# A change to a kernel

A Trainium2 kernel in Tile for eight cores. Each change is traced through the code before it is run; then its result is given, and at the end why.

## The reference

~~~python
import math
import jax, jax.numpy as jnp
from jax import lax
import numpy as np
D_MODEL = 1024
BATCH = 1
SEQ = 512
DEPTH = 1
N_MIXERS = 2
N_META = 16
N_HEADS = 16
HEAD_DIM = D_MODEL // N_HEADS
N_IDX_HEADS = 8
IDX_DIM = 64
TOPK_MAX = 256
Q_BLOCK = 128
REL_BUCKETS = 32
REL_MAX_DIST = 128
CONV_WIDTH = 31
D_FF = -(-8 * D_MODEL // (3 * 256)) * 256
LN_EPS = 1e-5
DEEPNORM_ALPHA = (2 * DEPTH) ** 0.25
DEEPNORM_BETA = (8 * DEPTH) ** -0.25
N_ATTN_LAYERS = (DEPTH + N_MIXERS - 1) // N_MIXERS
N_CONV_LAYERS = DEPTH // N_MIXERS
ATTN_W = N_HEADS * HEAD_DIM
SPLITS = [ATTN_W, 2 * ATTN_W, 3 * ATTN_W,
          3 * ATTN_W + N_IDX_HEADS * IDX_DIM,
          3 * ATTN_W + N_IDX_HEADS * IDX_DIM + IDX_DIM]
IN_W = SPLITS[-1] + N_IDX_HEADS
kernel_name = "hybrid_dsa_conformer_deepnorm"
def layer_norm(x, g, b):
    xf = x.astype(jnp.float32)
    mu = jnp.mean(xf, axis=-1, keepdims=True)
    var = jnp.mean(jnp.square(xf - mu), axis=-1, keepdims=True)
    return ((xf - mu) * lax.rsqrt(var + LN_EPS)).astype(x.dtype) * g + b
def t5_bucket(dist):
    max_exact = REL_BUCKETS // 2
    d = jnp.maximum(dist, 1).astype(jnp.float32)
    large = max_exact + (jnp.log(d / max_exact) / math.log(REL_MAX_DIST / max_exact)
                         * (REL_BUCKETS - max_exact)).astype(jnp.int32)
    large = jnp.minimum(large, REL_BUCKETS - 1)
    return jnp.where(dist < max_exact, dist, large)
def dsa_attention(h, w_in, w_o, rel_bias, k_top):
    B, T, _ = h.shape
    proj = h @ w_in
    q, k, v, qi, ki, wi = jnp.split(proj, SPLITS, axis=-1)
    q = q.reshape(B, T, N_HEADS, HEAD_DIM)
    k = k.reshape(B, T, N_HEADS, HEAD_DIM)
    v = v.reshape(B, T, N_HEADS, HEAD_DIM)
    qi = qi.reshape(B, T, N_IDX_HEADS, IDX_DIM)
    wi = wi * (N_IDX_HEADS ** -0.5 * IDX_DIM ** -0.5)
    n_blk = -(-T // Q_BLOCK)
    pad = n_blk * Q_BLOCK - T
    padq = lambda a: jnp.pad(a, [(0, 0), (0, pad)] + [(0, 0)] * (a.ndim - 2))
    q_p, qi_p, wi_p = padq(q), padq(qi), padq(wi)
    key_pos = jnp.arange(T)
    scale = HEAD_DIM ** -0.5
    gather = jax.vmap(lambda a, idx: a[idx])
    def block(i):
        q0 = i * Q_BLOCK
        qb = lax.dynamic_slice_in_dim(q_p, q0, Q_BLOCK, axis=1)
        qib = lax.dynamic_slice_in_dim(qi_p, q0, Q_BLOCK, axis=1)
        wib = lax.dynamic_slice_in_dim(wi_p, q0, Q_BLOCK, axis=1)
        t = q0 + jnp.arange(Q_BLOCK)
        causal = key_pos[None, :] <= t[:, None]
        idx_logits = jnp.einsum('bqhd,bsd->bqhs', qib, ki)
        score = jnp.einsum('bqhs,bqh->bqs', jax.nn.relu(idx_logits), wib).astype(jnp.float32)
        score = jnp.where(causal[None], score, -jnp.inf)
        top_val, top_idx = lax.top_k(score, k_top)
        valid = jnp.isfinite(top_val)
        k_sel = gather(k, top_idx)
        v_sel = gather(v, top_idx)
        dist = jnp.maximum(t[None, :, None] - top_idx, 0)
        bias = rel_bias[t5_bucket(dist)]
        logits = (jnp.einsum('bqhd,bqkhd->bqhk', qb, k_sel).astype(jnp.float32) * scale
                  + jnp.transpose(bias, (0, 1, 3, 2)).astype(jnp.float32))
        logits = jnp.where(valid[:, :, None, :], logits, -jnp.inf)
        p = jax.nn.softmax(logits, axis=-1).astype(v.dtype)
        return jnp.einsum('bqhk,bqkhd->bqhd', p, v_sel)
    out = lax.map(block, jnp.arange(n_blk))
    out = jnp.transpose(out, (1, 0, 2, 3, 4)).reshape(B, n_blk * Q_BLOCK, ATTN_W)[:, :T]
    return out @ w_o
def conformer_conv(h, w_pw1, b_pw1, w_dw, b_dw, ln_g, ln_b, w_pw2, b_pw2):
    D = h.shape[-1]
    a = h @ w_pw1 + b_pw1
    u = a[..., :D] * jax.nn.sigmoid(a[..., D:])
    y = lax.conv_general_dilated(u, w_dw[:, None, :], window_strides=(1,),
                                 padding=[(CONV_WIDTH - 1, 0)],
                                 dimension_numbers=('NWC', 'WIO', 'NWC'),
                                 feature_group_count=D) + b_dw
    y = jax.nn.silu(layer_norm(y, ln_g, ln_b))
    return y @ w_pw2 + b_pw2
def swiglu(h, w_gate, w_up, w_down):
    return (jax.nn.silu(h @ w_gate) * (h @ w_up)) @ w_down
def setup_float32(seed: int = 0) -> dict:
    key = jax.random.key(0)
    ks = jax.random.split(key, 24)
    nrm = lambda k, shape, s: jax.random.normal(k, shape, jnp.float32) * s
    D = D_MODEL
    col_scale = jnp.ones((IN_W,), jnp.float32).at[2 * ATTN_W:3 * ATTN_W].set(DEEPNORM_BETA)
    return {
        "x": nrm(ks[0], (BATCH, SEQ, D), 1.0),
        "meta_tokens": nrm(ks[1], (N_META, D), 1.0),
        "rel_bias": nrm(ks[2], (REL_BUCKETS, N_HEADS), 0.5),
        "w_in_attn": nrm(ks[3], (N_ATTN_LAYERS, D, IN_W), D ** -0.5) * col_scale,
        "w_o_attn": nrm(ks[4], (N_ATTN_LAYERS, ATTN_W, D), ATTN_W ** -0.5 * DEEPNORM_BETA),
        "w_pw1": nrm(ks[5], (N_CONV_LAYERS, D, 2 * D), D ** -0.5),
        "b_pw1": nrm(ks[6], (N_CONV_LAYERS, 2 * D), 0.02),
        "w_dw": nrm(ks[7], (N_CONV_LAYERS, CONV_WIDTH, D), CONV_WIDTH ** -0.5),
        "b_dw": nrm(ks[8], (N_CONV_LAYERS, D), 0.02),
        "conv_ln_g": 1.0 + nrm(ks[9], (N_CONV_LAYERS, D), 0.02),
        "conv_ln_b": nrm(ks[10], (N_CONV_LAYERS, D), 0.02),
        "w_pw2": nrm(ks[11], (N_CONV_LAYERS, D, D), D ** -0.5 * DEEPNORM_BETA),
        "b_pw2": nrm(ks[12], (N_CONV_LAYERS, D), 0.02),
        "ln1_g": 1.0 + nrm(ks[13], (DEPTH, D), 0.02),
        "ln1_b": nrm(ks[14], (DEPTH, D), 0.02),
        "ffn_w_gate": nrm(ks[15], (DEPTH, D, D_FF), D ** -0.5),
        "ffn_w_up": nrm(ks[16], (DEPTH, D, D_FF), D ** -0.5),
        "ffn_w_down": nrm(ks[17], (DEPTH, D_FF, D), D_FF ** -0.5 * DEEPNORM_BETA),
        "ln2_g": 1.0 + nrm(ks[18], (DEPTH, D), 0.02),
        "ln2_b": nrm(ks[19], (DEPTH, D), 0.02),
    }
def reference_float32(x, meta_tokens, rel_bias, w_in_attn, w_o_attn, w_pw1, b_pw1, w_dw, b_dw,
              conv_ln_g, conv_ln_b, w_pw2, b_pw2, ln1_g, ln1_b, ffn_w_gate, ffn_w_up,
              ffn_w_down, ln2_g, ln2_b):
    B, S, D = x.shape
    k_top = min(TOPK_MAX, S // 4)
    meta = jnp.broadcast_to(meta_tokens[None].astype(x.dtype), (B, N_META, D))
    h = jnp.concatenate([meta, x], axis=1)
    for i in range(DEPTH):
        j = i // N_MIXERS
        if i % N_MIXERS == 0:
            mix = dsa_attention(h, w_in_attn[j], w_o_attn[j], rel_bias, k_top)
        else:
            mix = conformer_conv(h, w_pw1[j], b_pw1[j], w_dw[j], b_dw[j],
                                 conv_ln_g[j], conv_ln_b[j], w_pw2[j], b_pw2[j])
        h = layer_norm(DEEPNORM_ALPHA * h + mix, ln1_g[i], ln1_b[i])
        ffn = swiglu(h, ffn_w_gate[i], ffn_w_up[i], ffn_w_down[i])
        h = layer_norm(DEEPNORM_ALPHA * h + ffn, ln2_g[i], ln2_b[i])
    return h[:, N_META:]
_drawn_inputs = setup_float32
def setup_float32(seed=0):
    import zlib
    import numpy as np
    out = dict(_drawn_inputs(seed))
    spreads = {}
    factors = {'rel_bias': 2.711, 'ln1_b': 2.746, 'ln2_g': 2.907, 'ln2_b': 2.842}
    for name, (base, spread) in spreads.items():
        noise = np.random.default_rng([zlib.crc32(name.encode()), seed]).standard_normal(out[name].shape)
        drawn = base * np.exp(spread * noise) if base else spread * noise
        out[name] = __import__('jax').numpy.asarray(drawn.astype(out[name].dtype))
    for name, factor in factors.items():
        out[name] = (out[name] * factor).astype(out[name].dtype)
    return out
def setup_inputs():
    return {k: jnp.asarray(v).astype(jnp.bfloat16) for k, v in setup_float32(0).items()}
def reference(**inputs):
    out = reference_float32(**{k: v.astype(jnp.float32) for k, v in inputs.items()})
    return jax.tree.map(lambda v: v.astype(jnp.bfloat16), out)
~~~

## The kernel

This version passes the check below. Lines that stand in the diff are not repeated here, as marked.

~~~python
import math
import numpy as np
import ml_dtypes
from concourse import mybir
import concourse.bass as bass
BF = mybir.dt.bfloat16
F32 = mybir.dt.float32
A = mybir.AluOpType
AF = mybir.ActivationFunctionType
X = mybir.AxisListType.X
G = [list(range(8))]
ALPHA = 2 ** 0.25
EPS = 1e-5
RND = 11
NEG = -1e30
# ... lines 16 to 22 stand in the diff
def _bucket(d):
    d = np.asarray(d)
    dd = np.maximum(d, 1).astype(np.float32)
    large = 16 + (np.log(dd / np.float32(16)) / np.float32(math.log(8.0)) * np.float32(16)).astype(np.int32)
    large = np.minimum(large, 31)
    return np.where(d < 16, d, large)
def _consts():
# ... lines 30 to 40 stand in the diff
    BS = (i[:, None] % 32 == i[None] % 32).astype(np.float32)
    M4 = (i[:, None] // 32 == np.arange(4)[None]).astype(np.float32)
    cf = np.concatenate([SW, BS, ep, M4], 1).astype(np.float32)
    caus = np.zeros((8, 128, 264), np.float32)
    oh = np.zeros((32, 1040), np.float32)
    u = np.arange(1040)
    oh[_bucket(np.maximum(527 - u, 0)), u] = 1.0
# ... lines 48 to 54 stand in the diff
SYNC = lambda: mybir.DependencyInfo(mybir.DependencyClass.Sync, mybir.DependencyReason.DATA)
def kernel(tc, ins, outs):
    nc = tc.nc
    cb_np, cf_np, caus_np, oh_np = _consts()
    cb_d = nc.inline_tensor(cb_np, "cb")
    cf_d = nc.inline_tensor(cf_np, "cf")
    caus_d = nc.inline_tensor(caus_np, "caus")
    oh_d = nc.inline_tensor(oh_np, "oh")
    W = ins["w_in_attn"][0]
    def after(inst, dep):
        tc.add_manual_dep(inst.ins, dep.ins.name, SYNC(), reason="dma order")
    with tc.sbuf_pool(name="sb", bufs=1) as sb, tc.sbuf_pool(name="wk", bufs=3) as wk, tc.psum_pool(name="ps", bufs=1) as ps, tc.manual_schedule():
        SL = [ps.tile([128, 1024], F32, name="S%d" % i) for i in range(2)]
        TF = ps.tile([128, 512], F32, name="TF")
        TB = TF[:].bitcast(BF)
        OA = ps.tile([128, 512], F32, name="OA")
        O = ps.tile([128, 512], F32, name="OB")
        Z = ps.tile([128, 512], F32, name="Z")
# ... lines 73 to 82 stand in the diff
        nc.sync.dma_start(out=mt[:], in_=ins["meta_tokens"][:, :])
        rb = sb.tile([32, 16], BF, name="rb")
        nc.sync.dma_start(out=rb[:], in_=ins["rel_bias"][:, :])
        wqi = sb.tile([128, 8, 512], BF, name="wqi", tag="qy")
        for i in range(4):
            nc.sync.dma_start(out=wqi[:, 2 * i:2 * i + 2, :], in_=W[256 * i:256 * i + 256, 3072:3584].rearrange("(k p) f -> p k f", p=128))
        oh = sb.tile([32, 1040], BF, name="oh")
        nc.sync.dma_start(out=oh[:], in_=oh_d[:, :])
        pid = nc.sync.partition_id()
        wkv = sb.tile([128, 3, 8, 128], BF, name="wkv")
        WO = (1024, 0, 2048)
# ... lines 94 to 100 stand in the diff
        nc.gpsimd.memset(qib[:], 0.0)
        def warm(n, out, dep=None, w=512):
            for i in range(n):
                m_ = nc.tensor.matmul(out[:, 0:w], fill[:, 0:128], fill[:, 0:w], start=True, stop=True)
                if i == 0 and dep is not None:
                    after(m_, dep)
        warm(4, Z[:])
        xTo = sb.tile([128, 8, 64], BF, name="xTo")
        for k in range(8):
            nc.tensor.transpose(TB[:, 64 * k:64 * k + 64], xo[:, 128 * k:128 * k + 128], ident[0:64, 0:64])
        nc.vector.tensor_copy(xTo[:].rearrange("p a b -> p (a b)"), TB[:, 0:512])
        warm(1, Z[:])
        pko = O[:, 0:64]
        for k in range(8):
            for b in range(2):
                nc.tensor.matmul(pko[64 * b:64 * b + 64, :], wki[:, k, 0:64], xTo[:, k, :], start=(k == 0), stop=(k == 7))
        kio = sb.tile([128, 64], BF, name="kio")
# ... lines 118 to 130 stand in the diff
        mhalf = sb.tile([128, 1], F32, name="mhalf")
# ... lines 132 to 147 stand in the diff
        M4 = cf[:, 280:284]
        warm(1, Z[:])
        pw = O[:, 64:68]
        for k in range(8):
            for b in range(2):
                nc.tensor.matmul(pw[64 * b:64 * b + 64, :], xTo[:, k, :], wki[:, k, 64 + b:72:2], start=(k == 0), stop=(k == 7))
        wi = sb.tile([128, 4], F32, name="wi")
        nc.vector.tensor_copy(wi[:], pw)
        D = sb.tile([128, 4, 64], BF, name="D")
        for j in range(4):
            nc.vector.tensor_scalar(D[:, j, :], I2, wi[:, j:j + 1], None, A.mult)
        mT = sb.tile([128, 8, 16], BF, name="mT")
        for k in range(8):
            nc.tensor.transpose(TB[:, 512 + 16 * k:528 + 16 * k], mt[:, 128 * k:128 * k + 128], ident[0:16, 0:16])
        nc.scalar.copy(mT[:].rearrange("p a b -> p (a b)"), TB[:, 512:640])
        def qi(k):
            for j in range(4):
                nc.tensor.matmul(SL[j // 2][:, 64 * (j % 2):64 * (j % 2) + 64], wqi[:, k, 128 * j:128 * j + 128], xTo[:, k, :], start=(k == 0 and j % 2 == 0), stop=(k == 7), skip_group_check=True)
        for k in range(4):
            qi(k)
        pkm = O[:, 128:144]
        for k in range(8):
            for b in range(2):
                nc.tensor.matmul(pkm[64 * b:64 * b + 64, :], wki[:, k, 0:64], mT[:, k, :], start=(k == 0), stop=(k == 7))
        nc.scalar.copy(kiT[:, 512:528], pkm)
        for k in range(4, 8):
            qi(k)
        for b in range(2):
            nc.vector.tensor_copy(qib[64 * b:64 * b + 64, 0:2, 64 * b:64 * b + 64], SL[0][64 * b:64 * b + 64, 0:128].rearrange("p (j r) -> p j r", j=2))
            nc.scalar.copy(qib[64 * b:64 * b + 64, 2:4, 64 * b:64 * b + 64], SL[1][64 * b:64 * b + 64, 0:128].rearrange("p (j r) -> p j r", j=2))
        vec = sb.tile([16, 1040], BF, name="vec")
        for o_, a, e in ((Z[:], 0, 512), (TF[:], 512, 1024), (O[:, 320:336], 1024, 1040)):
            nc.tensor.matmul(o_[0:16, :], rb[:], oh[:, a:e], start=True, stop=True)
            nc.scalar.copy(vec[:, a:e], o_[0:16, :])
        rl = sb.tile([128, 4, 528], BF, name="rl")
        psc = OA
        LG = [(SL[0][:, 0:512], SL[0][:, 512:528]), (Z[:], O[:, 256:272]), (SL[1][:, 0:512], SL[1][:, 512:528]), (TF[:], O[:, 288:304])]
        def lg(j):
            for o_, a, e in ((LG[j][0], 0, 512), (LG[j][1], 512, 528)):
                nc.tensor.matmul(o_, qib[:, j, :], kiT[:, a:e], start=True, stop=True)
            if j % 2 == 0:
                nc.vector.tensor_scalar(rl[:, j, :], SL[j // 2][:, 0:528], 0.0, None, A.max)
            else:
                nc.scalar.activation(rl[:, j, 0:512], LG[j][0], AF.Relu)
                nc.scalar.activation(rl[:, j, 512:528], LG[j][1], AF.Relu)
        def scm(j):
            for hf in range(2):
                o_ = psc[64 * hf:64 * hf + 64, :]
                nc.tensor.matmul(o_[:, 0:256], D[:, j, :], rl[:, j, hf:512:2], start=(j == 0), stop=(j == 3), skip_group_check=True)
                nc.tensor.matmul(o_[:, 256:264], D[:, j, :], rl[:, j, 512 + hf:528:2], start=False, stop=(j == 3), skip_group_check=True)
        for j in range(4):
            lg(j)
        scm(0)
        scm(1)
        scm(2)
        scm(3)
        sc = sb.tile([128, 264], F32, name="sc")
        nc.vector.tensor_tensor(sc[:], psc[:, 0:264], caus[:], A.add)
        wa = sb.tile([128, 264], F32, name="wa")
        tk = []
        def top(a, e):
            for r in range(a, e):
                cur = sc if r == 0 else wa
                m8 = L[:, 1 + 8 * r:9 + 8 * r]
                if r > 0:
                    nc.vector.match_replace(wa[:], L[:, 8 * r - 7:8 * r + 1], (sc if r == 1 else wa)[:], -3e38)
# ... lines 214 to 228 stand in the diff
        KV = sb.tile([128, 8, 1040], BF, name="KV")
        KVm = sb.tile([16, 8, 128], BF, name="KVm")
        pK = SL[0]
# ... lines 232 to 265 stand in the diff
            if lag == 0:
                return d_
            if len(chain) >= lag:
                after(d_, chain[-lag])
            else:
# ... lines 271 to 282 stand in the diff
        wu = sb.tile([128, 8, 352], BF, name="wu")
        for w_, nm in ((wg, "ffn_w_gate"), (wu, "ffn_w_up")):
            for i in range(2):
                ld(w_[:, 4 * i:4 * i + 4, :], ins[nm][0][512 * i:512 * i + 512, :].rearrange("(k p) f -> p k f", p=128))
        wd = sb.tile([128, 8, 3, 1024], BF, name="wd")
# ... lines 288 to 392 stand in the diff
                self.st = sb.tile([128, 6], F32, name=nm + "st")
                self.s4 = sb.tile([128, 4, 6], F32, name=nm + "s4")
                self.mv = sb.tile([128, 2], F32, name=nm + "mv")
                self.rstd = sb.tile([128, 1], F32, name=nm + "r")
                self.zg = sb.tile([128, 256], F32, name=nm + "zg")
                nc.tensor.matmul(pm, BS, EPT, start=True, stop=False, skip_group_check=True)
            def stats(self):
                nc.vector.bn_stats(self.st[:], self.z)
                nc.vector.tensor_tensor(self.s4[:], M4.unsqueeze(2).broadcast_to([128, 4, 6]), self.st[:].unsqueeze(1).broadcast_to([128, 4, 6]), A.mult)
                nc.tensor.matmul(self.pm, BS, self.s4[:].rearrange("p a b -> p (a b)"), start=False, stop=True, skip_group_check=True)
            def aggr(self):
                nc.vector.bn_aggr(self.mv[:], self.pm)
                nc.gpsimd.tensor_tensor(self.rstd[:], self.mv[:, 1:2], mhalf[:], A.pow)
                nc.vector.scalar_tensor_tensor(self.zg[:], self.z, self.mv[:, 0:1], self.g, A.subtract, A.mult)
            def fin(self):
                nc.vector.scalar_tensor_tensor(self.out, self.zg[:], self.rstd[:], self.b, A.mult, A.add)
        h1 = sb.tile([128, 2, 256], BF, name="h1")
        hTo = sb.tile([128, 2, 8, 32], BF, name="hTo")
        hT = sb.tile([128, 2, 8, 256], BF, name="hT", tag="xh")
# ... lines 412 to 419 stand in the diff
                nc.tensor.transpose(TH[ch][:, 128 * m:128 * m + 128], h1[:, ch, 128 * m:128 * m + 128], ident)
            c_ = nc.vector.tensor_copy(hTo[:, ch].rearrange("p k r -> p (k r)"), TH[ch])
            send(cc_f, ch, hT[:, ch], hTo[:, ch], "R p k f -> S p k (R f)")
            return c_
        def ffn(ch, ft):
            M = 128 if ft < 2 else 96
            t = GU[ch][ft]
            for w_, lo in ((wg, 0), (wu, 256)):
                for kk in range(8):
                    k = 2 * (kk % 4) + kk // 4
                    nc.tensor.matmul(t[0:M, lo:lo + 256], w_[:, k, 128 * ft:128 * ft + M], hT[:, ch, kk, :], start=(kk == 0), stop=(kk == 7), skip_group_check=True)
            sl = wk.tile([128, 256], BF, name="sl")
            nc.scalar.activation(sl[0:M, :], t[0:M, 0:256], AF.Silu)
            nc.vector.scalar_tensor_tensor(hid[0:M, ch, :, 32 * ft:32 * ft + 32], t[0:M, 256:512].rearrange("p (s r) -> p s r", s=8), 1.0 / ALPHA, sl[0:M, :].rearrange("p (s r) -> p s r", s=8), A.mult, A.mult)
        def h_send(i, ch, a, e):
            send(cc_f, i, hA[:, ch, :, a:e], hid[:, ch, :, a:e], "R p S f -> S p R f", "rearrange")
        def down(ch, fts):
            for ft in fts:
                M = 128 if ft < 2 else 96
                for r in range(8):
# ... lines 440 to 456 stand in the diff
                    after(d_, cc_f.triggers[1])
            for r in range(0, 8, 2):
                ld(wd[0:96, r:r + 2, 2, :], wd_in[r:r + 2, 256:352, :].rearrange("r p n -> p r n"), 3)
            for ft in range(3):
                ffn(0, ft)
            h_send(2, 0, 0, 96)
            ffn(1, 0)
            ffn(1, 1)
            h_send(3, 1, 0, 64)
            ffn(1, 2)
            h_send(4, 1, 64, 96)
            for ch in range(2):
                nc.tensor.matmul(pF[ch], ident, h1[:, ch], start=True, stop=False, skip_group_check=True)
            l2 = [LN(pF[ch], lnp["ln2_g"][:], lnp["ln2_b"][:], "l2%d" % ch, GU[0][ch][:, 0:24], y[:, ch]) for ch in range(2)]
            down(0, (0, 1, 2))
            down(1, (0,))
            l2[0].stats()
            down(1, (1, 2))
            l2[0].aggr()
            l2[0].fin()
            send(cc_f, 5, yA[:, 0], y[:, 0], "R p f -> S p R f")
            l2[1].stats()
# ... lines 479 to 485 stand in the diff
                eng.dma_start(out=out_v[ch, :, :, 256 * q:256 * q + 256], in_=yA[32 * q:32 * q + 32, ch])
~~~

## The check

Each version is built for the chip and then run in the instruction-level simulator with its race detector on. The run must end, and the outputs must be finite and agree with the reference within bounds. A version can fail by a data race, a semaphore race, a deadlock, NaN or inf, wrong values, a read of memory that it has not written, or a refusal by the build. The simulator fills memory that was never written with NaN and refuses most reads of bytes that still belong to an earlier tile. Tile gives a tile its slot at its first write; tiles of one tag take their slots in the order in which the code first writes them, while other ready work may be reordered; a deadlock over slots is found when the kernel is built.

## Change 1, to the kernel above

~~~diff
--- before.py
+++ after.py
@@ -16,7 +16,6 @@
 def input_shard_spec():
     C = ("core_a", "core_b", "hbm")
     return {
-        "x": (None, C, None),
         "ffn_w_gate": (None, None, C),
         "ffn_w_up": (None, None, C),
     }
@@ -30,11 +29,9 @@
     bf = ml_dtypes.bfloat16
     i = np.arange(128)
     ident = np.eye(128)
-    J2 = ((i[:, None] // 64 == i[None] // 64) & ((i[:, None] % 64) == 63 - (i[None] % 64))).astype(float)
-    E0 = ((i[:, None] // 64 == 0) & (i[:, None] % 64 == i[None] % 64)).astype(float)
-    E1 = ((i[:, None] // 64 == 1) & (i[:, None] % 64 == i[None] % 64)).astype(float)
+    J4 = ((i[:, None] // 32 == i[None] // 32) & ((i[:, None] % 32) == 31 - (i[None] % 32))).astype(float)
     I2 = (i[:, None] % 64 == np.arange(64)[None]).astype(float)
-    cb = np.concatenate([ident, I2, J2, E0, E1], 1).astype(bf)
+    cb = np.concatenate([ident, I2, J4], 1).astype(bf)
     SW = (i[:, None] == (i[None] + 64) % 128).astype(np.float32)
     ep = np.zeros((128, 24), np.float32)
     ep[:, 2::3] = 128.0 * EPS / ALPHA ** 2 / 4
@@ -48,7 +45,7 @@
     for c in range(8):
         for hf in range(2):
             pos = np.concatenate([16 + hf + 2 * np.arange(256), hf + 2 * np.arange(8)])
-            t = 16 + 64 * c + np.arange(64)
+            t = 16 + 32 * c + np.concatenate([np.arange(32), 256 + np.arange(32)])
             caus[c, hf * 64:hf * 64 + 64] = np.where(pos[None] <= t[:, None], -pos[None] * 1e-24, NEG)
     return cb, cf, caus, oh.astype(bf)
 PE_, DVE_, ACT_ = mybir.EngineType.PE, mybir.EngineType.DVE, mybir.EngineType.Activation
@@ -73,10 +70,12 @@
         def send(cc, i, out, in_, pattern, verb="repeat"):
             inc = cc.remote_dma_broadcast_einops(out, in_, remote_sem=cc.sems[i], **{verb: pattern})
             cc.wait_inc(cc.sems[i], inc, acquire=[out])
-        cb = sb.tile([128, 576], BF, name="cb")
+        cb = sb.tile([128, 320], BF, name="cb")
         nc.sync.dma_start(out=cb[:, 0:192], in_=cb_d[:, 0:192])
         xo = sb.tile([64, 1024], BF, name="xo")
-        nc.sync.dma_start(out=xo[:], in_=ins["x"][0])
+        pida = nc.scalar.partition_id()
+        for ch in range(2):
+            nc.scalar.dma_start(out=xo[32 * ch:32 * ch + 32, :], in_=ins["x"][0, bass.ds(pida * 32 + 256 * ch, 32), :])
         wki = sb.tile([128, 8, 72], BF, name="wki")
         nc.sync.dma_start(out=wki[:], in_=W[:, 3584:3656].rearrange("(k p) f -> p k f", p=128))
         mt = sb.tile([16, 1024], BF, name="mt")
@@ -94,7 +93,7 @@
         nc.sync.dma_start(out=wkv[:, 0], in_=W[:, bass.ds(pid * 128 + WO[0], 128)].rearrange("(k p) f -> p k f", p=128))
         ident = cb[:, 0:128]
         I2 = cb[:, 128:192]
-        J2 = cb[:, 192:320]
+        J4 = cb[:, 192:320]
         fill = sb.tile([128, 512], BF, name="fill")
         nc.gpsimd.memset(fill[:], 0.0)
         qib = sb.tile([128, 4, 128], BF, name="qib")
@@ -118,13 +117,15 @@
         nc.vector.tensor_copy(kio[:], pko)
         kiT = sb.tile([128, 528], BF, name="kiT")
         xT = sb.tile([128, 8, 512], BF, name="xT", tag="xh")
-        with tc.collective(replica_groups=G, shared_outs=[kiT[:, 0:512], xT[:]], sems=2) as cc_a:
-            send(cc_a, 0, kiT[:, 0:512], kio[:], "R p f -> S p (R f)")
-            send(cc_a, 1, xT[:], xTo[:], "R p k f -> S p k (R f)")
-        qb = sb.tile([128, 8, 128], BF, name="qb")
+        with tc.collective(replica_groups=G, shared_outs=[kiT[:, 0:512], xT[:]], sems=3) as cc_a:
+            send(cc_a, 0, kiT[:, 0:512].rearrange("p (c n) -> p c n", c=2), kio[:].rearrange("p (c r) -> p c r", c=2), "R p c f -> S p c (R f)")
+            for ch in range(2):
+                send(cc_a, 1 + ch, xT[:, :, 256 * ch:256 * ch + 256], xTo[:, :, 32 * ch:32 * ch + 32], "R p k f -> S p k (R f)")
+        qb = sb.tile([128, 8, 2, 64], BF, name="qb")
         nc.gpsimd.memset(qb[:], 0.0)
         L = sb.tile([128, 130], F32, name="L")
         nc.gpsimd.memset(L[:, 0:1], 3e38)
+        nc.gpsimd.memset(L[:, 1 + 8 * RND:130], -3e38)
         mn = sb.tile([128, 130], F32, name="mn")
         onesf = sb.tile([128, 1], F32, name="onesf")
         nc.gpsimd.memset(onesf[:], 1.0)
@@ -132,16 +133,12 @@
         nc.gpsimd.memset(mhalf[:], -0.5)
         hid = sb.tile([128, 2, 8, 96], BF, name="hid")
         nc.gpsimd.memset(hid[:, :, :, 64:96], 0.0)
-        pb = []
-        for i in range(3):
-            p_ = sb.tile([128, 640], BF, name="p%d" % i)
-            nc.gpsimd.memset(p_[:, 528:640], 0.0)
-            pb.append(p_)
+        pb = [sb.tile([128, 528], BF, name="p%d" % i) for i in range(3)]
         caus = sb.tile([128, 264], F32, name="caus")
         nc.sync.dma_start(out=caus[:], in_=caus_d[bass.ds(pid, 1), :, :].rearrange("a p f -> (a p) f"))
         cf = sb.tile([128, 284], F32, name="cf")
         nc.sync.dma_start(out=cf[:], in_=cf_d[:, :])
-        nc.sync.dma_start(out=cb[:, 192:576], in_=cb_d[:, 192:576])
+        nc.sync.dma_start(out=cb[:, 192:320], in_=cb_d[:, 192:320])
         SW = cf[:, 0:128]
         BS = cf[:, 128:256]
         EPT = cf[:, 256:280]
@@ -214,15 +211,15 @@
                 tk.append(nc.vector.max(m8, cur[:]))
         top(0, RND)
         bv_d = nc.dram_tensor("bvec", [16, 592], BF)
-        nc.sync.dma_start(out=bv_d[:, :], in_=vec[:, bass.ds(448 - pid * 64, 592)])
+        nc.sync.dma_start(out=bv_d[:, :], in_=vec[:, bass.ds(224 - pid * 32, 592)])
         for i in (1, 2):
             nc.sync.dma_start(out=wkv[:, i], in_=W[:, bass.ds(pid * 128 + WO[i], 128)].rearrange("(k p) f -> p k f", p=128))
-        bias = sb.tile([128, 8, 528], BF, name="bias")
-        for b in range(2):
-            src = bass.AP(bv_d, b * 592, [[1, 64], [2 * 592, 8], [1, 528]])
-            nc.sync.dma_start(out=bias[64 * b:64 * b + 64, :, :], in_=src)
-        Ef = sb.tile([128, 2, 128], F32, name="Ef")
-        nc.scalar.copy(Ef[:].rearrange("p a b -> p (a b)"), cb[:, 320:576])
+        E4 = sb.tile([128, 4, 128], F32, name="E4")
+        for i in range(4):
+            nc.scalar.activation(E4[:, i, :], BS, AF.Copy, scale=M4[:, i:i + 1])
+        bias = sb.tile([128, 4, 528], BF, name="bias")
+        for h in range(4):
+            nc.sync.dma_start(out=bias[32 * h:32 * h + 32, :, :], in_=bass.AP(bv_d, h * 592, [[1, 32], [4 * 592, 4], [1, 528]]))
         kv = sb.tile([128, 1040], BF, name="kv")
         kvm = sb.tile([16, 128], BF, name="kvm")
         qT = sb.tile([128, 512], BF, name="qT")
@@ -232,34 +229,43 @@
         pQ = SL[1]
         pV = Z
         pVm = O
-        with tc.collective(replica_groups=G, shared_outs=[KV[:], KVm[:], qb[:]], sems=5) as cc_b:
+        with tc.collective(replica_groups=G, shared_outs=[KV[:], KVm[:], qb[:]], sems=7) as cc_b:
             for k in range(8):
                 nc.tensor.matmul(pK[:, 0:512], wkv[:, 0, k, :], xT[:, k, :], start=(k == 0), stop=(k == 7))
             for k in range(8):
                 nc.tensor.matmul(pK[:, 512:528], wkv[:, 0, k, :], mT[:, k, :], start=(k == 0), stop=(k == 7))
-            nc.scalar.copy(kv[:, 0:528], pK[:, 0:528])
+            nc.scalar.copy(kv[:, 16:528], pK[:, 0:512])
+            nc.scalar.copy(kv[:, 0:16], pK[:, 512:528])
             send(cc_b, 0, KV[:, :, 0:528], kv[:, 0:528], "R p f -> S p R f")
             for k in range(8):
                 nc.tensor.matmul(pQ[:, 0:512], wkv[:, 1, k, :], xT[:, k, :], start=(k == 0), stop=(k == 7))
             nc.scalar.mul(qT[:], pQ[:, 0:512], 0.125)
             for b in range(2):
-                send(cc_b, 1 + b, qb[64 * b:64 * b + 64, :, 64 * b:64 * b + 64], qT[64 * b:64 * b + 64, :].rearrange("p (s f) -> p s f", s=8), "R p S f -> S p R f", "rearrange")
+                for ch in range(2):
+                    send(cc_b, 1 + 2 * b + ch, qb[64 * b:64 * b + 64, :, ch, 32 * b:32 * b + 32], qT[64 * b:64 * b + 64, 256 * ch:256 * ch + 256].rearrange("p (s f) -> p s f", s=8), "R p S f -> S p R f", "rearrange")
             for k in range(8):
                 nc.tensor.matmul(pVm[0:16, 0:128], mT[:, k, :], wkv[:, 2, k, :], start=(k == 0), stop=(k == 7))
-            nc.scalar.copy(kvm[:], pVm[0:16, 0:128])
-            send(cc_b, 3, KVm[:], kvm[:], "R p f -> S p R f")
+            nc.scalar.mul(kvm[:], pVm[0:16, 0:128], 1.0 / ALPHA)
+            send(cc_b, 5, KVm[:], kvm[:], "R p f -> S p R f")
             for n in range(4):
                 for k in range(8):
                     nc.tensor.matmul(pV[:, 128 * n:128 * n + 128], xT[:, k, 128 * n:128 * n + 128], wkv[:, 2, k, :], start=(k == 0), stop=(k == 7))
-            nc.scalar.copy(kv[:, 528:1040], pV[:])
-            send(cc_b, 4, KV[:, :, 528:1040], kv[:, 528:1040], "R p f -> S p R f")
-        scf = sb.tile([128, 528], F32, name="scf")
+            nc.scalar.mul(kv[:, 528:1040], pV[:], 1.0 / ALPHA)
+            send(cc_b, 6, KV[:, :, 528:1040], kv[:, 528:1040], "R p f -> S p R f")
+        scf = [sb.tile([128, 272], F32, name="scfa"), sb.tile([128, 528], F32, name="scfb")]
+        def rows(out, ch, hf, src):
+            nc.tensor.matmul(out, E4[:, 2 * hf + ch, :], src, start=True, stop=True)
         for hf in range(2):
-            nc.tensor.matmul(TF[:, hf:512:2], Ef[:, hf, :], sc[:, 0:256], start=True, stop=True)
-            nc.tensor.matmul(OA[:, hf:16:2], Ef[:, hf, :], sc[:, 256:264], start=True, stop=True)
-        nc.scalar.copy(scf[:, 0:512], TF[:])
-        nc.scalar.copy(scf[:, 512:528], OA[:, 0:16])
-        wo = sb.tile([128, 8, 1024], BF, name="wo")
+            rows(TF[:, hf:256:2], 0, hf, sc[:, 0:128])
+            rows(TF[:, 256 + hf:272:2], 0, hf, sc[:, 256:264])
+        for hf in range(2):
+            rows(OA[:, hf:512:2], 1, hf, sc[:, 0:256])
+            rows(O[:, hf:16:2], 1, hf, sc[:, 256:264])
+        nc.scalar.copy(scf[0][:, 16:272], TF[:, 0:256])
+        nc.scalar.copy(scf[0][:, 0:16], TF[:, 256:272])
+        nc.scalar.copy(scf[1][:, 16:528], OA[:])
+        nc.scalar.copy(scf[1][:, 0:16], O[:, 0:16])
+        wo = sb.tile([128, 2, 4, 1024], BF, name="wo")
         chain = []
         def ld(out, in_, lag=3):
             d_ = nc.sync.dma_start(out=out, in_=in_)
@@ -271,12 +277,15 @@
                 after(d_, cc_b.triggers[0])
             chain.append(d_)
             return d_
-        for i in range(4):
-            ld(wo[:, 2 * i:2 * i + 2, :], ins["w_o_attn"][0][256 * i:256 * i + 256, :].rearrange("(k p) f -> p k f", p=128))
+        wo_in = ins["w_o_attn"][0].rearrange("(gp g h d) n -> gp g d h n", gp=2, g=2, h=4)
+        for gp in range(2):
+            for g2 in range(2):
+                ld(wo[64 * g2:64 * g2 + 64, gp], wo_in[gp, g2])
         xres = sb.tile([128, 2, 256], BF, name="xres")
         lnp = {nm: sb.tile([128, 256], BF, name=nm) for nm in ("ln1_g", "ln1_b", "ln2_g", "ln2_b")}
         for ch in range(2):
-            ld(xres[:, ch], bass.AP(ins["x"], 32 * 1024 * ch, [[256, 4], [1024, 32], [1, 256]]), 0)
+            for q in range(4):
+                ld(xres[32 * q:32 * q + 32, ch], ins["x"][0, bass.ds(pid * 32 + 256 * ch, 32), 256 * q:256 * q + 256], 0)
         for nm in lnp:
             ld(lnp[nm][:], bass.AP(ins[nm], 0, [[256, 4], [0, 32], [1, 256]]), 0)
         wg = sb.tile([128, 8, 352], BF, name="wg")
@@ -288,105 +297,100 @@
         wd_in = ins["ffn_w_down"][0].rearrange("(r f) n -> r f n", r=8)
         for r in range(4):
             ld(wd[:, r, 0:2, :], wd_in[r, 0:256, :].rearrange("(t p) n -> p t n", p=128))
-        oT = sb.tile([128, 8, 64], BF, name="oT")
+        on = sb.tile([128, 2, 4, 64], BF, name="on")
+        oT = sb.tile([128, 2, 2, 128], BF, name="oT")
         sm = sb.tile([128, 8], F32, name="sm")
         rs = sb.tile([128, 8], F32, name="rs")
         nb = sb.tile([128, 2, 528], F32, name="nb")
         nm = sb.tile([128, 8], F32, name="nm")
         pT = sb.tile([128, 2, 640], BF, name="pT")
-        msk = sb.tile([128, 528], BF, name="msk")
-        def qk(j):
-            s = SL[j % 2]
-            s1, s2 = s[:, 0:512], s[:, 512:528]
-            nc.tensor.matmul(s1, qb[:, j, :], KV[:, j, 0:512], start=True, stop=False)
-            nc.tensor.matmul(s2, qb[:, j, :], KV[:, j, 512:528], start=True, stop=False)
-            nc.tensor.matmul(s1, J2, bias[:, j, 16:528], start=False, stop=True)
-            nc.tensor.matmul(s2, J2, bias[:, j, 0:16], start=False, stop=True)
-        def ttr(j):
-            nc.vector.tensor_tensor_reduce(nb[:, j % 2, :], SL[j % 2][:, 0:528], msk[:], -1.0, 3e38, A.add, A.min, nm[:, j:j + 1])
-        def ex(j):
-            nc.scalar.activation(pb[j % 3][:, 0:528], nb[:, j % 2, :], AF.Exp, bias=nm[:, j:j + 1], scale=-1.0, accum_out=sm[:, j:j + 1])
-        def nrm(j):
-            nc.vector.reciprocal(rs[:, j:j + 1], sm[:, j:j + 1])
-            nc.vector.tensor_scalar(pb[j % 3][:, 0:528], pb[j % 3][:, 0:528], rs[:, j:j + 1], 1.0 / ALPHA, A.mult, A.mult)
-        def tr(j):
-            for n in range(5):
-                nc.tensor.transpose(TB[:, 128 * n:128 * n + 128], pb[j % 3][:, 128 * n:128 * n + 128], ident)
-        def ev(j, eng):
-            if eng == 0:
-                nc.scalar.copy(pT[:, j % 2, :], TB[:, 0:640])
-            else:
-                nc.vector.tensor_copy(pT[:, j % 2, :], TB[:, 0:640])
-        def av(j):
-            pt = pT[:, j % 2, :]
-            pO, c = (OA, 64 * j) if j < 6 else (O, 64 * (j - 6))
-            for n in range(5):
-                for b in range(2):
-                    o_ = pO[64 * b:64 * b + 64, c:c + 64]
-                    if n < 4:
-                        nc.tensor.matmul(o_, KV[:, j, 528 + 128 * n + 64 * b:528 + 128 * n + 64 * b + 64], pt[:, 128 * n + 64 * b:128 * n + 64 * b + 64], start=(n == 0), stop=False)
-                    else:
-                        nc.tensor.matmul(o_, KVm[:, j, 64 * b:64 * b + 64], pt[0:16, 512 + 64 * b:576 + 64 * b], start=False, stop=True)
-        pZ = (Z[:, 0:256], SL[0][:, 512:768])
-        def wom(a, e, ch):
-            for j in range(a, e):
-                for q in range(4):
-                    nc.tensor.matmul(pZ[ch][32 * q:32 * q + 32, :], oT[:, j, 32 * ch:32 * ch + 32], wo[:, j, 256 * q:256 * q + 256], start=False, stop=(j == 7), skip_group_check=True)
+        msk = [sb.tile([128, 272], BF, name="mska"), sb.tile([128, 528], BF, name="mskb")]
+        S = [SL[0], SL[1], Z, SL[0], SL[1], SL[0], SL[1], SL[0]]
+        NK = [272] * 4 + [528] * 4
+        pOc = (OA, O)
+        pZ = (Z[:, 256:512], OA[:, 0:256])
+        TO = (Z[:, 0:128].bitcast(BF), OA[:, 256:384].bitcast(BF))
+        def qk(i):
+            ch, g, s_ = i // 4, i % 4, S[i]
+            for a, e in ((0, min(512, NK[i])), (512, NK[i])):
+                if e > a:
+                    o_ = 256 - 256 * ch
+                    nc.tensor.matmul(s_[:, a:e], J4, bias[:, g, o_ + a:o_ + e], start=True, stop=False, skip_group_check=True)
+                    for hh in range(2):
+                        nc.tensor.matmul(s_[64 * hh:64 * hh + 64, a:e], qb[:, 2 * g + hh, ch, :], KV[:, 2 * g + hh, a:e], start=False, stop=True, skip_group_check=True)
+        def ttr(i):
+            n = NK[i]
+            nc.vector.tensor_tensor_reduce(nb[:, i % 2, 0:n], S[i][:, 0:n], msk[i // 4][:], -1.0, 3e38, A.add, A.min, nm[:, i:i + 1])
+        def ex(i):
+            n = NK[i]
+            nc.scalar.activation(pb[i % 3][:, 0:n], nb[:, i % 2, 0:n], AF.Exp, bias=nm[:, i:i + 1], scale=-1.0, accum_out=sm[:, i:i + 1])
+        def tr(i):
+            nt = 2 + 2 * (i // 4)
+            for n in range(nt):
+                nc.tensor.transpose(TB[:, 128 * n:128 * n + 128], pb[i % 3][:, 16 + 128 * n:144 + 128 * n], ident)
+            nc.tensor.transpose(TB[:, 128 * nt:128 * nt + 128], pb[i % 3][:, 0:128], ident)
+        def ev(i):
+            w_ = 384 + 256 * (i // 4)
+            nc.scalar.copy(pT[:, i % 2, 0:w_], TB[:, 0:w_])
+        def av(i):
+            ch, g = i // 4, i % 4
+            nt = 2 + 2 * ch
+            for n in range(nt + 1):
+                K = 128 if n < nt else 16
+                for h in range(4):
+                    hp, b = 2 * g + h // 2, h % 2
+                    v_ = KV[:, hp, 528 + 128 * n + 64 * b:592 + 128 * n + 64 * b] if n < nt else KVm[:, hp, 64 * b:64 * b + 64]
+                    nc.tensor.matmul(pOc[ch][32 * h:32 * h + 32, 64 * g:64 * g + 64], pT[0:K, i % 2, 128 * n + 32 * h:128 * n + 32 * h + 32], v_, start=(n == 0), stop=(n == nt), skip_group_check=True)
+        def oev(a, e):
+            ch = a // 4
+            nc.vector.reciprocal(rs[:, a:e], sm[:, a:e])
+            nc.vector.tensor_tensor(on[:, ch, a % 4:a % 4 + e - a, :], pOc[ch][:, 64 * (a % 4):64 * (a % 4 + e - a)].rearrange("p (g d) -> p g d", d=64), rs[:, a:e].unsqueeze(2).broadcast_to([128, e - a, 64]), A.mult)
+        def otr(ch, a, e):
+            for gp in range(a, e):
+                nc.tensor.transpose(TO[ch][:, 128 * gp:128 * gp + 128], on[:, ch, 2 * gp:2 * gp + 2, :].rearrange("p g d -> p (g d)"), ident)
+            nc.scalar.copy(oT[:, ch, a:e, :].rearrange("p g r -> p (g r)"), TO[ch][:, 128 * a:128 * e])
+        def wom(ch, a, e):
+            if a == 0:
+                nc.tensor.matmul(pZ[ch], ident, xres[:, ch], start=True, stop=False, skip_group_check=True)
+            for gp in range(a, e):
+                for h in range(4):
+                    for q in range(4):
+                        nc.tensor.matmul(pZ[ch][32 * q:32 * q + 32, :], oT[:, ch, gp, 32 * h:32 * h + 32], wo[:, gp, h, 256 * q:256 * q + 256], start=False, stop=(gp == 1 and h == 3), skip_group_check=True)
         pL = O
-        tau = sb.tile([128, 1], F32, name="tau")
+        tau = sb.tile([128, 2], F32, name="tau")
         fl = sb.tile([128, 1], F32, name="fl")
         fi = sb.tile([1, 1], mybir.dt.int32, name="fi")
-        def thr(n):
+        def lists(ch, n):
+            rows(pL[:, 0:n + 1], ch, 0, L[:, 0:n + 1])
+            rows(pL[:, 130:131 + n], ch, 1, L[:, 0:n + 1])
+        def thr(ch, n):
             lo = 128 - n
-            nc.vector.tensor_tensor(mn[:, lo:n + 1], L[:, lo:n + 1], pL[:, lo:n + 1][:, ::-1], A.min)
-            nc.vector.tensor_reduce(tau[:], mn[:, lo:n + 1], X, A.max)
-            nc.vector.tensor_scalar(tau[:], tau[:], -1e29, None, A.max)
+            t = tau[:, ch:ch + 1]
+            nc.vector.tensor_copy(mn[:, lo:n + 1], pL[:, 130 + lo:131 + n][:, ::-1])
+            nc.vector.tensor_tensor(mn[:, lo:n + 1], pL[:, lo:n + 1], mn[:, lo:n + 1], A.min)
+            nc.vector.tensor_reduce(t, mn[:, lo:n + 1], X, A.max)
+            nc.vector.tensor_scalar(t, t, -1e29, None, A.max)
+        def mask(ch):
+            nc.vector.tensor_scalar(msk[ch][:], scf[ch][:], tau[:, ch:ch + 1], NEG, A.is_lt, A.mult)
         NT = 8 * RND
         warm(3, Z[:])
-        nc.tensor.matmul(pL[:, 0:NT + 1], SW, L[:, 0:NT + 1], start=True, stop=True)
-        nc.vector.tensor_tensor(fl[:], L[:, NT:NT + 1], pL[:, 128 - NT:129 - NT], A.is_gt)
+        nc.tensor.matmul(pL[:, 300:301], SW, L[:, 128 - NT:129 - NT], start=True, stop=True)
+        lists(0, NT)
+        nc.vector.tensor_tensor(fl[:], L[:, NT:NT + 1], pL[:, 300:301], A.is_gt)
         nc.tensor.matmul(TF[0:1, 0:1], fl[:], onesf[:], start=True, stop=True)
-        for j in range(2):
-            qk(j)
-        thr(NT)
+        qk(0)
+        qk(1)
+        thr(0, NT)
         nc.vector.tensor_copy(fi[:], TF[0:1, 0:1])
-        nc.vector.tensor_scalar(msk[:], scf[:], tau[:], NEG, A.is_lt, A.mult)
+        mask(0)
         more = nc.values_load(fi[0:1, 0:1], engines=(PE_, DVE_), min_val=0, max_val=128)
         with tc.If(more > 0):
             top(RND, 16)
-            nc.tensor.matmul(pL[:, 0:129], SW, L[:, 0:129], start=True, stop=True)
-            thr(128)
-            nc.vector.tensor_scalar(msk[:], scf[:], tau[:], NEG, A.is_lt, A.mult)
-        warm(5, Z[:])
-        ttr(0)
-        ex(0)
-        ttr(1)
-        ex(1)
-        qk(2)
-        nrm(0)
-        for j in range(8):
-            tr(j)
-            ev(j, 0 if j < 6 else 1)
-            if j + 3 < 8:
-                qk(j + 3)
-            if j + 2 < 8:
-                ttr(j + 2)
-                ex(j + 2)
-            if j + 1 < 8:
-                nrm(j + 1)
-            if j > 0:
-                av(j - 1)
-            if j == 6:
-                nc.tensor.matmul(pZ[0], ident, xres[:, 0], start=True, stop=False, skip_group_check=True)
-                nc.scalar.copy(oT[:, 0:6, :].rearrange("p a b -> p (a b)"), OA[:, 0:384])
-            if j == 7:
-                wom(0, 6, 0)
-        av(7)
-        nc.tensor.matmul(pZ[1], ident, xres[:, 1], start=True, stop=False, skip_group_check=True)
-        wom(0, 6, 1)
-        nc.vector.tensor_copy(oT[:, 6:8, :].rearrange("p a b -> p (a b)"), O[:, 0:128])
-        wom(6, 8, 0)
-        wom(6, 8, 1)
+            lists(0, 128)
+            thr(0, 128)
+            mask(0)
+        warm(3, Z[:])
+        lists(1, 128)
         class LN:
             def __init__(self, z, g, b, nm, pm, out):
                 self.z, self.g, self.b, self.pm, self.out = z, g, b, pm, out
@@ -412,8 +416,8 @@
         hA = sb.tile([128, 2, 8, 96], BF, name="hA")
         y = sb.tile([128, 2, 256], BF, name="y")
         yA = sb.tile([128, 2, 8, 256], BF, name="yA", tag="qy")
-        GU = [[SL[1][:, 0:512], OA[:], SL[1][:, 512:1024]], [SL[0][:, 0:512], TF[:], SL[0][:, 512:1024]]]
-        TH = (SL[0][:, 0:128].bitcast(BF), TF[:, 0:128].bitcast(BF))
+        GU = [[SL[1][:, 0:512], SL[0][:, 0:512], SL[1][:, 512:1024]], [SL[0][:, 512:1024], OA[:], TF[:]]]
+        TH = (Z[:, 0:128].bitcast(BF), TF[:, 0:128].bitcast(BF))
         pF = (O[:, 0:256], Z[:, 0:256])
         def h_out(ch):
             for m in range(2):
@@ -440,17 +444,50 @@
                     for q in range(4):
                         nc.tensor.matmul(pF[ch][32 * q:32 * q + 32, :], hA[0:M, ch, r, 32 * ft:32 * ft + 32], wd[0:M, r, ft, 256 * q:256 * q + 256], start=False, stop=(r == 7 and ft == 2), skip_group_check=True)
         with tc.collective(replica_groups=G, shared_outs=[hT[:], hA[:], yA[:]], sems=7) as cc_f:
-            l1 = [LN(pZ[ch], lnp["ln1_g"][:], lnp["ln1_b"][:], "l1%d" % ch, O[:, 256 + 32 * ch:280 + 32 * ch], h1[:, ch]) for ch in range(2)]
-            l1[0].stats()
-            l1[1].stats()
-            warm(6, SL[1][:, 0:512])
-            l1[0].aggr()
-            l1[0].fin()
-            h_out(0)
-            l1[1].aggr()
-            l1[1].fin()
+            ttr(0)
+            ex(0)
+            ttr(1)
+            ex(1)
+            qk(2)
+            for i in range(8):
+                tr(i)
+                ev(i)
+                if i + 3 < 8:
+                    qk(i + 3)
+                if i == 0:
+                    thr(1, 128)
+                if i + 2 < 8:
+                    ttr(i + 2)
+                    ex(i + 2)
+                if i == 0:
+                    mask(1)
+                if i == 5:
+                    otr(0, 0, 2)
+                if i > 0:
+                    av(i - 1)
+                if i == 4:
+                    oev(0, 4)
+                if i == 5:
+                    wom(0, 0, 2)
+                    l1a = LN(pZ[0], lnp["ln1_g"][:], lnp["ln1_b"][:], "l10", Z[:, 128:152], h1[:, 0])
+                if i == 6:
+                    l1a.stats()
+                    l1a.aggr()
+                    l1a.fin()
+                    oev(4, 6)
+                if i == 7:
+                    otr(1, 0, 1)
+                    h_out(0)
+                    wom(1, 0, 1)
+            av(7)
+            oev(6, 8)
+            l1b = LN(pZ[1], lnp["ln1_g"][:], lnp["ln1_b"][:], "l11", O[:, 300:324], h1[:, 1])
+            otr(1, 1, 2)
+            wom(1, 1, 2)
+            l1b.stats()
+            l1b.aggr()
+            l1b.fin()
             cp = h_out(1)
-            warm(8, SL[1][:, 0:512], cp)
             for r in range(4, 8):
                 d_ = ld(wd[:, r, 0:2, :], wd_in[r, 0:256, :].rearrange("(t p) n -> p t n", p=128))
                 if r == 4:
@@ -479,7 +516,7 @@
             l2[1].aggr()
             l2[1].fin()
             send(cc_f, 6, yA[:, 1], y[:, 1], "R p f -> S p R f")
-        out_v = outs[0][0].rearrange("(R c r) f -> c r R f", R=8, c=2)
+        out_v = outs[0][0].rearrange("(c R r) f -> c r R f", R=8, c=2)
         for ch in range(2):
             for q in range(4):
                 eng = nc.scalar if ch == 1 and q % 2 else nc.sync
~~~

### Trace

1. Hunks in diff order.
- Shard spec drops `x`. `_consts`: J2/E0/E1 become `J4`, `cb` shrinks to 320 columns, and the `caus` query order becomes two chunks of 32.
- `xo` loads in two scalar-queue DMAs at `pida * 32 + 256 * ch`.
- `cc_a` has 3 semaphores and `cc_b` 7. `qb` becomes [128,8,2,64], the `L` tail gets a memset, and `pb` shrinks.
- `bvec` slice, `bias` [128,4,528], `E4`, K columns reordered meta-first, V scaled by 1/ALPHA, `scf` split in two, `wo` and `xres` layouts.
- The attention body is rewritten over 8 units (chunk ch, group g). PSUM roles become `S`, `pOc = (OA, O)`, `pZ = (Z[:, 256:512], OA[:, 0:256])`, `TO = (Z[:, 0:128], OA[:, 256:384])`.
- `GU` and `TH` are remapped. The attention loop moves inside `cc_f`, and the output rearrange becomes `(c R r)`.

2. Token order. Core c holds rows 32c and 256+32c of `x`. `xT[:, :, 256 * ch ...]` receives "(R f)", so its column is 256ch+32R+f, the natural token order; `kiT` is the same through its two-chunk view. `caus` uses `t = 16 + 32 * c + {0..31, 256..287}`, which agrees. The output `(c R r)` agrees. `pid` is a sync value used on sync, and `pida` a scalar value used on scalar. Semaphore indices reach 2 in `cc_a` and 6 in `cc_b`, inside 3 and 7.

3. Does the bias slice address the right distances? `vec[u]` encodes distance 527-u, and `bvec` starts at u = 224-32c. For chunk 0, query 16+32c+r and key a need u = 511-32c-r+a, which is `bvec` column 287-r+a. `J4` picks partition 31-r, and `o_ = 256` gives 31-r+256+a, the same. For chunk 1, 31-r+a is needed and given. The largest column is 31+527 = 558, below 592. Head 4g+h is at `h * 592` plus g·4·592. This closes.

4. Scores. `qb[64b.., :, ch, 32b..]` is block diagonal over a zeroed tile, so the 64 output rows at 64hh are head 2hh+b, row r. `J4` opens columns a:e with start over all 128 partitions, then each half adds. Columns 512:528 lie in the second bank of `SL`. Chunk 0 needs keys 0..16+224+31 = 271, hence 272 columns, and unit 2 in `Z` uses only one bank.

5. Are `S` slots reused before being read? `qk(3)` to SL[0] follows `ttr(0)`. `qk(5)` at i=2 follows `ttr(3)` of i=1. `qk(6)` at i=3 follows `ttr(4)` of i=2. `qk(7)` at i=4 follows `ttr(5)` of i=3. `Z` is read by `ttr(2)` at i=0, long before `otr(0,0,2)` at i=5. `pb` and `nb` rotate behind their readers in program order, and Tile derives those waits.

6. Thresholds. `E4[:, 2*hf+ch]` replicates source rows 32(2hf+ch)+r over all four row groups, matching `sc` rows 64hf+32ch+r. `lists(1, 128)` reads `L[:, 0:129]`: column 0 is memset, 1..88 come from `top(0, RND)`, and 89..128 from the new memset or the If. The -3e38 entries cannot win the max. With NT=88, the swapped L[40] is placed at `pL[:, 300:301]`, outside 0:89 and 130:219. Each tensor operation takes only one PSUM tensor: `thr` first copies the reversed list to `mn`.

7. AV. For each quadrant h, `start=(n == 0)` opens columns 64g, and that quadrant's group finishes at n = nt before the next g opens. Real keys take `pb` columns 16+128n, and meta takes the first 16 rows of the transpose of columns 0:128. `KV` columns 528+128n agree. `on` rows are (h, r); the transpose gives (g, d) by (h, r); `wo` partitions 64g2+d carry head 8gp+4g2+h. The layout closes.

8. Chunk 0 projection in bank Z. i=5: `otr(0, 0, 2)` transposes both gp into `Z[:, 0:128]` and copies them out. `wom(0, 0, 2)` then opens `pZ[0]` with the residual and adds gp 0 and 1. Only after that does `LN` open `Z[:, 128:152]`. Does that start lose `pZ[0]`? It clears bits, not data, and `pZ[0]` takes no more matmuls. `l1a.stats()` adds to `pm` at i=6, and `h_out(0)` transposes into Z only at i=7. Closed.

9. Chunk 1 projection in bank OA. i=7, quoting the order:
`otr(1, 0, 1)`, `h_out(0)`, `wom(1, 0, 1)`; after the loop `av(7)`, `oev(6, 8)`, `otr(1, 1, 2)`, `wom(1, 1, 2)`.
`wom(1, 0, 1)` issues `ident, xres[:, 1], start=True` into OA[:, 0:256], then 16 matmuls for gp 0 with start=False. The group is still open, since stop needs `gp == 1 and h == 3`.
`otr(1, 1, 2)` then writes `TO[1][:, 128:256]`, the fp32 columns 320:384 of OA: disjoint columns, but the same 2 KiB bank and all four quadrants. Does that touch the group? The Trainium skill's PSUM page says that a transpose of 2-byte elements clears the bank's written-bits as a first matmul does, whatever its flag. `on` is BF, so this is such a transpose.
After it, the bits of OA[:, 0:256] are clear on all quadrants. `wom(1, 1, 2)` has a==1, so no residual matmul is issued. Its matmul at h=0 for q=0 finds clear bits in quadrant 0 and overwrites columns 0:256; h=1..3 then add. q=1..3 do the same in their quadrants.

10. What remains in `pZ[1]` is only gp 1's contribution, heads 8..15. The residual `x` and heads 0..7 are lost. `l1b` normalizes that, so h1 for chunk 1, its FFN and output rows 256..511 are wrong, though finite. Could ordering save it? The matmuls and transposes are on TensorE in program order under `manual_schedule()`, and the transpose needs `oev(6, 8)`, which follows `av(7)`. Tile's dependencies order accesses but do not restore bits. The group check is bypassed for `wom` by `skip_group_check=True`; nothing printed shows a refusal.

11. Remaining places. `l1b`'s `pm` at O[:, 300:324] opens after `oev(6, 8)` has read O. `GU` and `TH` reuse banks whose readers come earlier. `hT` reuses `xT`, last read in the projections before `cc_f`. SBUF shrinks: `bias` loses 4224 bytes per partition against about 1 KiB more each for `E4`, `scf` and the new `on` and 544 bytes for `msk`. No earlier fault is seen.

12. Ranking: the transpose in OA between the two halves of an open accumulation is certain on every schedule, raises no error, and corrupts half of the rows by a whole residual. No NaN follows, since the overwritten sums are finite and the variance is ordinary. Forecast: the run ends and the comparison finds wrong values.

Verdict before the run: it gives wrong values (chance of passing: 5 in 100).

### Result

The version gave wrong values.

~~~text
AssertionError: relative error 9.771502e-01 > 2e-2
assert 0.9771501572228408 < 0.02
~~~

## Trying a fix

Step 9 found this: the second `otr` transpose clears OA's bits while `pZ[1]` is open. The message's 9.771502e-01 against 2e-2 fits step 10's half of the rows being nearly unrelated. A repair is to put `TO[1]` outside OA; Z holds no open group then.

~~~diff
--- before.py
+++ after.py
@@ -310,5 +310,5 @@
         pOc = (OA, O)
         pZ = (Z[:, 256:512], OA[:, 0:256])
-        TO = (Z[:, 0:128].bitcast(BF), OA[:, 256:384].bitcast(BF))
+        TO = (Z[:, 0:128].bitcast(BF), Z[:, 256:384].bitcast(BF))
         def qk(i):
             ch, g, s_ = i // 4, i % 4, S[i]
~~~

Between the two `wom` calls of chunk 1 nothing else writes OA, so gp 1 adds to the residual and gp 0. In Z, `pZ[0]` and its `pm` are finished after `l1a.aggr()`, `h_out(0)` uses other columns, and `pF[1]` starts anew later. The new risk is waiting on `l1a` readers, all earlier in program order, so no cycle arises. No tile grows. A second hidden numeric fault remains possible but seems unlikely, given the error's size. Chance of passing: 90 in 100.

The patched version passed the check.

The run confirms that with `TO[1]` in Z the version meets the bounds and no race or deadlock is reported; the patched version was not run on a chip. The patch cures the fault. It gives up the separate bank: the chunk 1 transposes now share Z with the `l1a` readers and `h_out(0)`, and may wait there. Running both `otr(1, ...)` calls before `wom(1, 0, 2)` would also serve by the same rule, at the cost of the early half; that order was not run.

## Why change 1 failed

The deciding rule is the one on the Trainium skill's PSUM page that step 9 names: a PE transpose of 2-byte elements clears the written-bits of its bank on the quadrants it writes, whatever its flag. Before the change no transpose entered a bank with an open projection sum: `pZ` lay in Z and SL[0], and the attention transposes went to TF. The page's rule was measured on trn2, so a chip would lose the same sums (not run).

The trace in hindsight. The forecast was right. Step 9 decided it, by following OA through the calls of chunk 1; step 10 drew the consequence.

Recounted and holding: bias column 287-r+a and largest 558 below 592 in step 3; 272 keys for chunk 0 in step 4; transpose columns 320:384 and 16 matmuls for gp 0 in step 9; `bias` shrinking by 4224 bytes and `msk` growing by 544 in step 11.

The failing run already settled the doubt in step 10 about a refusal: it reached the comparison. The patched version moves only `TO[1]` and passed, so in the simulator the layouts of steps 2 to 8 hold within the check's bounds. No second fault showed. The step 10 remark on the group check rests on `skip_group_check=True`, not on the checker's source.

To carry over. When a change places a PE transpose of 1- or 2-byte elements, or any matmul with `start=True`, in PSUM, check every accumulation group still open in that bank and those quadrants: disjoint columns do not protect a sum that later takes `start=False` matmuls.
